# A change to a kernel

A Trainium2 kernel in raw Bass. Each change is traced through the code before it is run; then its result is given, and at the end why.

## The inputs

From the reference program:

~~~python
D_MODEL = 2048
BATCH = 1
SEQ = 256
DEPTH = 2
D_CONV = 512
D_HGRN = 768
D_RET = 768
D_MIX = D_CONV + D_HGRN + D_RET
CONV_WIDTH = 31
HGRN_HEAD_DIM = 128
HGRN_HEADS = D_HGRN // HGRN_HEAD_DIM
RET_HEAD_DIM = 128
RET_HEADS = D_RET // RET_HEAD_DIM
CHUNK = 64
D_FF = 4 * D_MODEL
ROPE_BASE = 10000.0
LN_EPS = 1e-5
DEEPNORM_ALPHA = (2.0 * DEPTH) ** 0.25
DEEPNORM_BETA = (8.0 * DEPTH) ** -0.25
SPLITS = (D_CONV, D_CONV,
          D_HGRN, D_HGRN, D_HGRN, D_HGRN,
          D_RET, D_RET, D_RET, D_RET)
D_IN = sum(SPLITS)
HEAD_DIM = 128
GRID_W = 64
NA_HEADS = 6
NA_WIN_H = 8
NA_WIN_W = 16
DN_HEADS = 6
DN_CONV = 5
DN_CHUNK = 64
MEM_HEADS = 4
MEM_LEN = 256
DIFF_HEADS = 6
DIFF_VDIM = 2 * HEAD_DIM
Q_BLOCK = 128
ROPE_THETA = 10000.0
EPS = 1e-6
N_EVEN = (DEPTH + 1) // 2
N_ODD = DEPTH // 2
NA_W = NA_HEADS * HEAD_DIM
DN_W = DN_HEADS * HEAD_DIM
MEM_W = MEM_HEADS * HEAD_DIM
DIFF_W = DIFF_HEADS * DIFF_VDIM
MIX_W = NA_W + DN_W + MEM_W
def setup_inputs(seed=0):
    out = dict(first_inputs(seed))
    for name, value in second_inputs(seed + 1).items():
        if name != "x":
            out[name + "_2"] = value
    return out
def setup_inputs(seed=0):
    import zlib
    import numpy as np
    out = dict(_drawn_inputs(seed))
    spreads = {}
    factors = {'b_dw': 5.812,
     'conv_ln_g': 8.0,
     'conv_ln_b': 8.0,
     'hgrn_lb': 8.0,
     'hgrn_norm_g': 8.0,
     'ret_gn_g': 8.0,
     'ret_gn_b': 8.0,
     'mem_norm_g_2': 8.0,
     'na_q_norm_2': 8.0,
     'na_k_norm_2': 8.0,
     'na_rpb_2': 8.0,
     'dn_dt_bias_2': 8.0,
     'dn_out_norm_2': 3.271,
     'e_mem_q_norm_2': 8.0,
     'e_mem_k_norm_2': 8.0,
     'df_q_norm_2': 7.211,
     'df_k_norm_2': 8.0,
     'df_subln_2': 12.714,
     'o_mem_q_norm_2': 8.0,
     'o_mem_k_norm_2': 8.0}
    for name, (base, spread) in spreads.items():
        noise = np.random.default_rng([zlib.crc32(name.encode()), seed]).standard_normal(out[name].shape)
        drawn = base * np.exp(spread * noise) if base else spread * noise
        out[name] = __import__('jax').numpy.asarray(drawn.astype(out[name].dtype))
    for name, factor in factors.items():
        out[name] = (out[name] * factor).astype(out[name].dtype)
    return out
~~~

## The kernel

This version passes the check below. Parts that the changes do not touch are left out, as marked.

~~~python
import math
import numpy as np
import concourse.bass as bass
from concourse import mybir
F32 = mybir.dt.float32
F32R = mybir.dt.float32r
I32 = mybir.dt.int32
ACT = mybir.ActivationFunctionType
ALU = mybir.AluOpType
AX_X = mybir.AxisListType.X
P = 128
SEQ = 256
# ... lines 13 to 17 left out
DEPTH = 2
# ... lines 19 to 22 left out
CONV_C = 512
CONV_W = 31
D_IN = 2 * CONV_C + 8 * HW
LN_EPS = 1e-5
EPS = 1e-6
ALPHA = (2.0 * DEPTH) ** 0.25
# ... lines 29 to 31 left out
class Count:
    def __init__(self, sem, made=0):
        self.sem = sem
        self.made = self.first = made
        self.seen = {}
    def up(self, n=1):
        self.made += n
        return self.sem, n
    def now(self):
        return self.sem, self.made
    def next(self, who, n=1):
        self.seen[who] = self.seen.get(who, self.first) + n
        return self.sem, self.seen[who]
# ... lines 45 to 82 left out
def set_up(nc, dram, out):
# ... lines 84 to 86 left out
    def sb(name, address, shape, dtype=F32):
        size = 4 * int(np.prod(shape[1:]))
        return nc.alloc_sbuf_tensor_at("sb_" + name, shape, dtype, offset=base + address)
# ... lines 90 to 94 left out
    k.sb, k.sb_small = sb, small
    K = 1024
# ... lines 97 to 128 left out
    k.t1 = t0 + 5 * K
    k.t2 = t0 + 21 * K
    k.ps_unit = nc.alloc_psum_tensor("ps_unit", [P, 2, TT, NC], F32)
    k.ps = nc.alloc_psum_tensor("ps_mix", [P, 4, NC], F32)
    def count(*names):
        return (Count(nc.alloc_semaphore(name)) for name in names)
    def later(made, *earlier):
        for old in earlier:
            k.taken_over.append((old, made))
        return (Count(old.sem, made) for old in earlier)
    k.count, k.later, k.taken_over = count, later, []
# ... lines 140 to 151 left out
    k.consts_in, k.x_in, k.row_in, k.eps_set, k.turn_source = count("consts_in", "x_in", "row_in", "eps_set", "turn_source")
    k.turned, k.turn_hi, k.turn_lo, k.pos_in, k.angles = count("turned", "turn_hi", "turn_lo", "pos_in", "angles")
    k.rotary, k.aggregated, k.root, k.normed, k.dve_step = count("rotary", "aggregated", "root", "normed", "dve_step")
    k.act_step, k.pool_step, k.stored = count("act_step", "pool_step", "stored")
# ... lines 156 to 233 left out
        self.done, self.blocks = 0, units * BLOCKS
# ... lines 235 to 262 left out
def residual(dve, k, b0, u, chunk):
    wait_unit(dve, k, b0, u)
    cols = bass.ds(chunk * NC, NC)
    k.nc.vector.tensor_tensor(k.x[:, :, cols], k.x[:, :, cols], k.ps_unit[:, u % 2],
                              ALU.add).then_inc(k.evacuated, BLOCKS)
    dve.wait_ge(k.evacuated, b0 + (u + 3) * BLOCKS)
    for t in range(TT):
        last = k.nc.vector.bn_stats(k.stats[:, t, bass.ds(chunk, 1), :].rearrange("p c s -> p (c s)"), k.x[:, t, cols])
# ... lines 271 to 318 left out
def dve_layer_norm(dve, k, units, done, run=no_blocks, after=no_step):
# ... lines 320 to 323 left out
        last = v.bn_aggr(k.mv[:, t, :], k.stats[:, t].rearrange("p c s -> p (c s)"))
# ... lines 325 to 330 left out
    for c in range(D // NC):
# ... lines 332 to 338 left out
        for t in range(TT):
            last = v.scalar_tensor_tensor(k.x[:, t, cols], k.x[:, t, cols], k.rstd[:, t:t + 1], k.shift[:, cols],
                                          ALU.mult, ALU.add)
# ... lines 342 to 375 left out
    done = layer * FF_GROUPS * 4
# ... lines 377 to 414 left out
    done = layer * FF_GROUPS * 4
# ... lines 416 to 442 left out
    done = layer * FF_GROUPS * 4
# ... lines 444 to 454 left out
    done = layer * FF_GROUPS * 4
# ... lines 456 to 458 left out
        for u in range(FF_UNITS):
            for j in range(4, 8):
                dve_split(dve, k, b0, u * BLOCKS + j)
                if between:
                    between(u, j - 4)
            if 1 <= u <= 4:
                dve.wait_ge(k.f_hi_ready, n + u)
                part = slice(4 * (u - 1), 4 * u)
                k.nc.vector.tensor_tensor(k.f_lo[:, part, :], turned_unit(k, u - 1), k.f_hi[:, part, :].bitcast(F32),
                                          ALU.subtract).then_inc(k.f_lo_ready, 1)
            for j in range(8, 12):
                if u >= 4 and j == 11:
                    residual(dve, k, b0, u, u - 4)
                dve_split(dve, k, b0, u * BLOCKS + j)
                if between:
                    between(u, j - 4)
    with dve.Fori(0, FF_GROUPS - 1 if between else FF_GROUPS) as q:
        group(q)
    if between:
        group(FF_GROUPS - 1, between)
CA, CG = 0, CONV_C
HQ, HF, HI, HG = (2 * CONV_C + n * HW for n in range(4))
RQ, RK, RV, RG = (2 * CONV_C + (4 + n) * HW for n in range(4))
LEVELS = 7
# ... lines 483 to 488 stand in the diff
        at = P * kt if kt < 4 else HQ + P * (kt - 4) if kt < 10 else RQ + P * (kt - 10)
        return k.proj[:, t, at:at + P]
    return tile
def first_buffers(k):
    K = 1024
    w, t1, t2 = k.scratch, k.t1, k.t2
    k.conv_rows = k.sb("conv_rows", t1, [CONV_W + 1, CONV_C])
    k.conv_gain = k.sb("conv_gain", t1 + 2 * K, [P, CONV_C])
# ... lines 497 to 502 stand in the diff
    k.h_d0 = k.sb("h_d0", t1 + 6 * K, [P, n])
    k.h_s = k.sb("h_s", t2, [P, 3 * HEADS, P])
    k.h_lf = k.sb("h_lf", t2, [P, n])
    k.h_lb_rows = k.sb("h_lb_rows", t2 + 6 * K, [DEPTH, HW])
    k.h_gain = k.sb("h_gain", t2 + 9 * K, [P, HW])
    k.h_d1 = k.sb("h_d1", t2 + 12 * K, [P, n])
    k.h_k, k.h_q = k.proj[:, :, HF:HF + HW], k.proj[:, :, HQ:HQ + HW]
    k.h_lb = k.sb_small("h_lb", [P, HEADS, DEPTH])
    k.h_log = k.sb_small("h_log", [P, 4, HEADS])
    k.h_ms = k.sb_small("h_ms", [P, TT * HEADS])
    k.conv_stats = k.sb_small("conv_stats", [P, TT, 6])
    k.conv_mv = k.sb_small("conv_mv", [P, TT, 2])
    k.conv_rstd = k.sb_small("conv_rstd", [P, TT])
    k.mem = k.sb("mem", t2, [P, TT, D])
    k.mem_gain = k.sb("mem_gain", k.p0 + 48 * K, [P, D])
    k.mem_stats = k.sb_small("mem_stats", [P, TT, D // NC, 6])
    k.mem_mv = k.sb_small("mem_mv", [P, TT, 2])
    k.mem_root = k.sb_small("mem_root", [P, TT])
    k.r_s = k.sb("r_s", t2, [P, HEADS, 3 * P])
    k.r_mask = k.sb("r_mask", t2 + 9 * K, [P, HEADS, SEQ])
    k.r_gain = k.sb("r_gain", t2 + 15 * K, [P, HW])
    k.r_shift = k.sb("r_shift", t1, [P, HW])
    k.r_work = k.sb("r_work", t1 + 12 * K, [P, 2, HEADS, HALF])
    k.r_stats = k.sb_small("r_stats", [P, TT * HEADS, 6])
# ... lines 527 to 532 stand in the diff
    k.conv_root, k.conv_linear, k.conv_done, k.h_fT, k.h_f_read = \
        count("conv_root", "conv_linear", "conv_done", "h_fT", "h_f_read")
    k.h_kx, k.h_key, k.h_qT, k.h_query, k.h_cumulated = count("h_kx", "h_key", "h_qT", "h_query", "h_cumulated")
    k.h_o, k.h_square, k.h_msq, k.h_root, k.h_gated = count("h_o", "h_square", "h_msq", "h_root", "h_gated")
    k.r_roped, k.r_rope_free, k.r_qT, k.r_q, k.r_kT = count("r_roped", "r_rope_free", "r_qT", "r_q", "r_kT")
    k.r_k, k.r_o, k.r_var, k.r_root, k.r_key_roped = count("r_k", "r_o", "r_var", "r_root", "r_key_roped")
    k.conv_tap, k.h_rel, k.h_decay, k.h_factors, k.h_scores = count("conv_tap", "h_rel", "h_decay", "h_factors", "h_scores")
    k.h_score_kept, k.r_scores, k.r_kept, k.conv_rows_in, k.conv_norm_in = \
        count("h_score_kept", "r_scores", "r_kept", "conv_rows_in", "conv_norm_in")
    k.h_gain_in, k.h_mask_in, k.r_rows_in, k.h_lb_in, k.h_softplus = \
        count("h_gain_in", "h_mask_in", "r_rows_in", "h_lb_in", "h_softplus")
    k.h_softplus2, k.h_delta, k.h_lb_log, k.h_lbT = count("h_softplus2", "h_delta", "h_lb_log", "h_lbT")
def head_view(ap):
    return ap.rearrange("p (h s) -> p h s", h=HEADS)
def in_halves(buffer):
    return buffer[:].rearrange("p (x n) -> p x n", x=2)
def tile_of(halves, n):
    x, n = divmod(n, HEADS)
    return halves[:, x, n * P:(n + 1) * P]
def head_of(halves, h):
    x, h = divmod(h, HEADS // 2)
    return halves[:, x, h * SEQ:(h + 1) * SEQ]
def level_mask(k, n):
    return k.proj[:, n // 4, CG + n % 4 * P:CG + (n % 4 + 1) * P]
def dve_positions(dve, k):
    v = k.nc.vector
    def step(ins):
        ins.then_inc(*k.dve_step.up())
        dve.wait_ge(*k.dve_step.now())
    dve.wait_ge(k.pos_in.sem, 32)
    step(v.tensor_copy(k.pos_f[:], k.pos_i[:]))
    for t in range(TT):
        last = v.tensor_scalar(k.cos[:, t, :], k.inv_freq[:], k.pos_f[:, t:t + 1], None, ALU.mult)
# ... lines 566 to 568 left out
    step(v.tensor_scalar(k.turns[:], k.turns[:], near, None, ALU.add))
    step(v.tensor_scalar(k.turns[:], k.turns[:], near, None, ALU.subtract))
    first, second = 6.28125, 2029 / 2.0 ** 20
    for part in (first, second, 2 * math.pi - first - second):
        step(v.scalar_tensor_tensor(k.cos[:], k.turns[:], -part, k.cos[:], ALU.mult, ALU.add))
    pi = 3.1415925
    step(v.tensor_scalar(k.sin[:], k.cos[:], pi, -pi, ALU.min, ALU.max))
    step(v.tensor_scalar(k.cos[:], k.cos[:], math.pi / 2, None, ALU.add))
    step(v.tensor_scalar(k.turns[:], k.cos[:], math.pi, -2 * math.pi, ALU.is_gt, ALU.mult))
    step(v.tensor_tensor(k.cos[:], k.cos[:], k.turns[:], ALU.add))
# ... lines 579 to 583 left out
def pool_first_rows(pool, k, l):
    d = k.dram
    with k.nc.allow_non_contiguous_dma(reason="short rows"):
        pool.dma_start(k.conv_rows[0:CONV_W, :], d["w_dw"][l]).then_inc(*k.conv_rows_in.up(16))
        pool.dma_start(k.conv_rows[CONV_W:CONV_W + 1, :], d["b_dw"][l:l + 1, :]).then_inc(*k.conv_rows_in.up(16))
        pool.dma_start(k.conv_gain[:], d["conv_ln_g"][l].partition_broadcast(P)).then_inc(*k.conv_norm_in.up(16))
        pool.dma_start(k.conv_shift[:], d["conv_ln_b"][l].partition_broadcast(P)).then_inc(*k.conv_norm_in.up(16))
        pool.dma_start(k.h_gain[:], d["hgrn_norm_g"][l].partition_broadcast(P)).then_inc(*k.h_gain_in.up(16))
        if l:
            pool.dma_start(k.h_lb_rows[:], d["hgrn_lb"]).then_inc(*k.h_lb_in.up(16))
    k.nc.gpsimd.memset(k.conv_u[:, :, 0:CONV_W - 1], 0.0).then_inc(*k.conv_pad.up())
    pool.wait_ge(*k.conv_gated.next("pool"))
    masks = d["c_levels"].rearrange("p (n t) -> p n t", n=LEVELS)
    for t, first, end in ((0, 0, 4), (1, 4, LEVELS)):
        to = k.proj[:, t, CG:CG + (end - first) * P].rearrange("p (n i) -> p n i", n=end - first)
        pool.dma_start(to, masks[:, first:end, :]).then_inc(*k.h_mask_in.up(16))
def act_conv(act, k, l, run):
    a = k.nc.scalar
    act.wait_ge(*run.evacuated(0))
    cg = k.proj[:, :, CG:CG + CONV_C]
    a.activation(cg, cg, ACT.Sigmoid).then_inc(*k.conv_gate.up())
    run(28)
    act_hgrn_gates(act, k, l, run)
    upto(run, 40 + LATE * l)
    act.wait_ge(*k.conv_var.next("act"))
    a.activation(k.conv_rstd[:], k.conv_mv[:, :, 1], ACT.Sqrt, bias=k.eps[:, 0:1]).then_inc(*k.conv_root.up())
    run(2)
# ... lines 611 to 616 stand in the diff
    for c in range(4):
        last = k.nc.tensor.transpose(k.ps[:, 0, c * 32:(c + 1) * 32], k.conv_rows[:, c * P:(c + 1) * P],
                                     k.ident[0:CONV_W + 1, 0:CONV_W + 1])
    last.then_inc(*k.conv_weights.up())
    pe.wait_ge(*k.conv_gated.next("pe"))
    for c in range(4):
        for t in range(TT):
            last = k.nc.tensor.transpose(k.ps[:, 1 + c // 2, (c % 2) * SEQ + t * P:(c % 2) * SEQ + (t + 1) * P],
                                         k.proj[:, t, CA + c * P:CA + (c + 1) * P], k.ident)
    last.then_inc(*k.conv_turned.up())
    run(22)
    pe.wait_ge(*k.conv_tap.next("pe", 1))
# ... lines 629 to 635 stand in the diff
    last.then_inc(*k.conv_back.up())
def dve_conv(dve, k, l, run):
    v = k.nc.vector
    ca = k.proj[:, :, CA:CA + CONV_C]
    dve.wait_ge(*k.conv_gate.next("dve"))
    v.tensor_tensor(ca, ca, k.proj[:, :, CG:CG + CONV_C], ALU.mult).then_inc(*k.conv_gated.up())
    run(5)
    dve.wait_ge(*k.conv_weights.next("dve"))
    v.tensor_copy(k.conv_w[:], k.ps[:, 0, 0:P].rearrange("p (c k) -> p c k", c=4)).then_inc(*k.dve_step.up())
    dve.wait_ge(*k.conv_turned.next("dve"))
    v.tensor_copy(k.conv_u[:, :, CONV_W - 1:CONV_T],
                  k.ps[:, 1:3, :].rearrange("p b (a s) -> p (b a) s", a=2)).then_inc(*k.dve_step.up())
    dve.wait_ge(*k.conv_pad.next("dve"))
# ... lines 649 to 660 stand in the diff
        dve_hgrn_gates(dve, k, l, tap)
    run(3 + LATE * l)
    dve.wait_ge(*k.conv_back.next("dve"))
    for t in range(TT):
        v.bn_stats(k.conv_stats[:, t, :], k.ps[:, 1 + t, :]).then_inc(*k.dve_step.up())
    dve.wait_ge(*k.dve_step.now())
    for t in range(TT):
        last = v.bn_aggr(k.conv_mv[:, t, :], k.conv_stats[:, t, :])
    last.then_inc(*k.conv_var.up())
    dve.wait_ge(*k.conv_norm_in.next("dve", 32))
    dve.wait_ge(*k.conv_var.now())
    for t in range(TT):
        v.scalar_tensor_tensor(k.proj[:, t, CA:CA + CONV_C], k.ps[:, 1 + t, :], k.conv_mv[:, t, 0:1], k.conv_gain[:],
                               ALU.subtract, ALU.mult).then_inc(*k.dve_step.up())
    run(2)
    dve.wait_ge(*k.conv_root.next("dve"))
    v.reciprocal(k.conv_rstd[:], k.conv_rstd[:]).then_inc(*k.dve_step.up())
    dve.wait_ge(*k.dve_step.now())
    for t in range(TT):
        y = k.proj[:, t, CA:CA + CONV_C]
        last = v.scalar_tensor_tensor(y, y, k.conv_rstd[:, t:t + 1], k.conv_shift[:], ALU.mult, ALU.add)
    last.then_inc(*k.conv_linear.up())
def hgrn_turn(k, at):
    for h in range(HEADS):
# ... lines 685 to 688 left out
def pe_hgrn_gates(pe, k, l, run):
    if l:
        pe.wait_ge(*k.h_lb_in.next("pe", 16))
        for h in range(HEADS):
            last = k.nc.tensor.transpose(k.ps[:, 3, h * DEPTH:(h + 1) * DEPTH], k.h_lb_rows[:, h * P:(h + 1) * P],
                                         k.ident[0:DEPTH, 0:DEPTH])
# ... lines 695 to 697 left out
def pe_hgrn(pe, k, l, run):
    tensor = k.nc.tensor
    upto(run, 43 + LATE * l)
# ... lines 701 to 710 left out
        else:
            run(3)
            left = right = in_halves((k.h_d0, k.h_d1)[level % 2])
            pe.wait_ge(*k.h_factors.next("pe"))
            pe.wait_ge(*k.h_score_kept.next("pe"))
        for n in range(HEADS if level == LEVELS else 2 * HEADS):
            s, t = (2 * n, 2 * n + 1) if level == LEVELS else (n, n)
            last = tensor.matmul(scores[:, n, :], tile_of(left, s), tile_of(right, t), start=True, stop=True)
        last.then_inc(*k.h_scores.up())
    run(2)
    pe.wait_ge(*k.h_score_kept.next("pe"))
    pe.wait_ge(*run.evacuated(5))
    for t in range(TT):
        for h in range(HEADS):
            o = scores[:, t * HEADS + h, :]
            v = slice(HI + h * HD, HI + (h + 1) * HD)
            last = tensor.matmul(o, k.h_s[:, TT * h + t, :], k.proj[:, t, v], start=True, stop=t == 0)
            if t:
                last = tensor.matmul(o, k.h_s[:, TT * HEADS + h, :], k.proj[:, 0, v], start=False, stop=True)
    last.then_inc(*k.h_o.up())
def act_hgrn_gates(act, k, l, run):
    a = k.nc.scalar
    def step(ins):
        ins.then_inc(*k.act_step.up())
# ... lines 735 to 740 stand in the diff
        act.wait_ge(*k.h_lb_log.next("act"))
# ... lines 742 to 748 stand in the diff
    else:
        act.wait_ge(*k.h_delta.next("act"))
# ... lines 751 to 757 stand in the diff
    a = k.nc.scalar
    act.wait_ge(*run.evacuated(2))
    a.activation(k.h_q, k.h_q, ACT.Silu).then_inc(*k.h_qsilu.up())
    upto(run, 43 + LATE * l)
    for level in range(LEVELS + 1):
        run(3)
        d = (k.h_d0, k.h_d1)[level % 2]
        act.wait_ge(*k.h_rel.next("act"))
        a.activation(d[:], d[:], ACT.Exp).then_inc(*k.h_decay.up())
    run(2)
    act.wait_ge(*run.evacuated(6))
    hg = k.proj[:, :, HG:HG + HW]
    a.activation(hg, hg, ACT.Sigmoid).then_inc(*k.h_gate.up())
    run(4)
    act.wait_ge(*k.h_o.next("act"))
    a.activation(k.h_d0[:].rearrange("p (b s) -> p b s", b=3), k.ps[:, 0:3, :], ACT.Square).then_inc(*k.h_square.up())
    run(2)
    act.wait_ge(*k.h_msq.next("act"))
    a.activation(k.h_ms[:], k.h_ms[:], ACT.Sqrt, scale=1.0 / HD, bias=k.eps[:, 0:1]).then_inc(*k.h_root.up())
def pool_hgrn(pool, k):
    g = k.nc.gpsimd
    pool.wait_ge(*k.h_cumulated.next("pool"))
    for level in range(LEVELS + 1):
        half = 128 if level == LEVELS else 64 >> level
        blocks = HEADS * SEQ // (2 * half)
        if level >= 2:
            pool.wait_ge(*k.h_scores.next("pool", 2 if level == 2 else 1))
        c = k.h_cum[:].rearrange("p (b x s) -> p b x s", b=blocks, x=2)
        d = (k.h_d0, k.h_d1)[level % 2][:].rearrange("p (b x s) -> p b x s", b=blocks, x=2)
        middle = c[:, :, 0, half - 1:half].to_broadcast([P, blocks, half])
        g.tensor_tensor(d[:, :, 0, :], middle, c[:, :, 0, :], ALU.subtract)
        if level == LEVELS:
            last = g.tensor_copy(d[:, :, 1, :], c[:, :, 1, :])
        else:
            last = g.tensor_tensor(d[:, :, 1, :], c[:, :, 1, :], middle, ALU.subtract)
        last.then_inc(*k.h_rel.up())
    k.h_scores.next("pool", 2)
def pool_hgrn_gate(pool, k):
    g = k.nc.gpsimd
    hg = k.proj[:, :, HG:HG + HW]
    pool.wait_ge(*k.h_gain_in.next("pool", 16))
    pool.wait_ge(*k.h_gate.next("pool"))
    g.tensor_tensor(hg, hg, k.h_gain[:].unsqueeze(1).to_broadcast([P, TT, HW]), ALU.mult).then_inc(*k.h_gated.up())
def dve_hgrn_gates(dve, k, l, tap):
    v = k.nc.vector
    def step(ins):
        ins.then_inc(*k.dve_step.up())
# ... lines 805 to 811 stand in the diff
        if l:
            dve.wait_ge(*k.h_lbT.next("dve"))
            step(v.tensor_copy(k.h_lb[:], k.ps[:, 3, 0:HEADS * DEPTH].rearrange("p (h n) -> p h n", h=HEADS)))
            v.tensor_tensor(delta, k.h_lb[:, :, 1], k.h_lb[:, :, 0], ALU.subtract).then_inc(*k.h_lb_log.up())
    elif tap == 26:
# ... lines 817 to 822 stand in the diff
            v.scalar_tensor_tensor(log_lb, delta, 0.0, work, ALU.min, ALU.subtract)
            step(v.tensor_scalar(log_1m, delta, 0.0, -1.0, ALU.max, ALU.mult))
            step(v.tensor_tensor(log_1m, log_1m, work, ALU.subtract))
            v.tensor_scalar(log_lb, log_lb, LOG_LB_MAX, None, ALU.min)
            step(v.tensor_scalar(log_1m, log_1m, LOG_1M_LB_MIN, None, ALU.max))
            step(v.tensor_tensor(delta, log_1m, log_lb, ALU.subtract))
            for h in range(HEADS):
                last = v.tensor_scalar(head_view(k.h_lf[:])[:, h, :], head_view(k.h_lf[:])[:, h, :], delta[:, h:h + 1], None,
                                       ALU.add)
            last.then_inc(*k.h_delta.up())
def dve_hgrn(dve, k, l, run):
    v = k.nc.vector
    def step(ins):
        ins.then_inc(*k.dve_step.up())
        dve.wait_ge(*k.dve_step.now())
    f = k.ps[:, 0:3, :].rearrange("p b s -> p (b s)")
    dve.wait_ge(*k.conv_linear.now())
    if l:
        log_lb = k.h_log[:, 0, :]
        dve.wait_ge(*k.h_softplus2.next("dve"))
        step(v.tensor_scalar(k.h_lf[:], k.h_lf[:], 0.0, None, ALU.max))
        for h in range(HEADS):
            last = v.scalar_tensor_tensor(head_view(k.h_lf[:])[:, h, :], head_view(k.h_d1[:])[:, h, :],
                                          log_lb[:, h:h + 1], head_view(k.h_lf[:])[:, h, :], ALU.add, ALU.add)
        step(last)
# ... lines 848 to 851 left out
    v.tensor_tensor_scan(k.h_cum[:], k.h_d0[:], k.h_lf[:], 0.0, ALU.mult, ALU.add).then_inc(*k.h_cumulated.up())
    upto(run, 44 + LATE * l)
# ... lines 854 to 867 left out
    def keep(level):
        dve.wait_ge(*k.h_scores.next("dve"))
        kept = k.h_s[:, 0:2 * HEADS, :]
        if level < 0:
            ins = v.tensor_tensor(kept, scores, k.ident.unsqueeze(1).to_broadcast([P, 2 * HEADS, P]), ALU.mult)
        elif level == LEVELS:
            ins = v.tensor_copy(k.h_s[:, 2 * HEADS:, :], scores[:, 0:HEADS, :])
        else:
            mask = level_mask(k, level).unsqueeze(1).to_broadcast([P, 2 * HEADS, P])
# ... lines 877 to 887 left out
    v.tensor_reduce(k.h_ms[:], k.h_d0[:].rearrange("p (n e) -> p n e", e=HD), AX_X, ALU.add).then_inc(*k.h_msq.up())
# ... lines 889 to 895 left out
    for t in range(TT):
        yt = head_view(k.proj[:, t, HQ:HQ + HW])
        last = v.tensor_tensor(yt, yt, k.h_ms[:, t * HEADS:(t + 1) * HEADS].unsqueeze(2).to_broadcast([P, HEADS, HD]),
# ... lines 899 to 904 left out
def upto(run, n):
    run(max(min(n, run.blocks) - run.done, 0))
def pool_rotate(pool, k, at):
    g = k.nc.gpsimd
    def step(ins):
        ins.then_inc(*k.pool_step.up())
        pool.wait_ge(*k.pool_step.now())
    for t in range(TT):
        x = k.proj[:, t, at:at + HW].rearrange("p (h x s) -> p h x s", h=HEADS, x=2)
        x1, x2 = x[:, :, 0, :], x[:, :, 1, :]
        cos, sin = (a[:, t, :].unsqueeze(1).to_broadcast([P, HEADS, HALF]) for a in (k.cos, k.sin))
# ... lines 916 to 921 left out
        last = g.tensor_tensor(x2, x2, w1, ALU.add)
        step(last)
def pool_retention(pool, k, l):
    d = k.dram
    pool_hgrn_gate(pool, k)
    pool.wait_ge(k.rotary.sem, 1)
# ... lines 928 to 936 left out
def pe_retention(pe, k, l, run):
# ... lines 938 to 945 left out
    upto(run, 78 + LATE * l)
# ... lines 947 to 949 left out
    upto(run, 82 + LATE * l)
# ... lines 951 to 953 left out
    upto(run, 84 + LATE * l)
    pe.wait_ge(*k.r_k.next("pe"))
    for h in range(HEADS):
        if h == 4:
            upto(run, 86 + LATE * l)
# ... lines 959 to 964 left out
    upto(run, 88 + LATE * l)
# ... lines 966 to 978 left out
def act_retention(act, k, l, run):
# ... lines 980 to 984 left out
    upto(run, 79 + LATE * l)
    act.wait_ge(*k.r_qT.next("act"))
    keep(RQ, 0).then_inc(*k.r_q.up())
    upto(run, 83 + LATE * l)
    act.wait_ge(*k.r_kT.next("act"))
    keep(RK, 3).then_inc(*k.r_k.up())
    upto(run, 91 + LATE * l)
# ... lines 992 to 997 left out
def dve_retention(dve, k, l, run):
    v = k.nc.vector
    def step(ins):
        ins.then_inc(*k.dve_step.up())
        dve.wait_ge(*k.dve_step.now())
    v.memset(k.r_rstd[:], 0.0).then_inc(*k.r_rope_free.up())
    upto(run, 85 + LATE * l)
    dve.wait_ge(*k.r_rows_in.next("dve", 48))
    for h in range(HEADS):
        if h == 4:
            upto(run, 87 + LATE * l)
# ... lines 1009 to 1012 left out
    upto(run, 89 + LATE * l)
# ... lines 1014 to 1016 left out
        last = v.bn_stats(k.r_stats[:, n, :], o[:, n, :])
    step(last)
    for n in range(TT * HEADS):
        last = v.bn_aggr(k.r_mv[:, n, :], k.r_stats[:, n, :])
    last.then_inc(*k.r_var.up())
    upto(run, 92 + LATE * l)
# ... lines 1023 to 1033 left out
    step(v.tensor_tensor(y, y, k.r_gain[:].unsqueeze(1).to_broadcast([P, TT, HW]), ALU.mult))
    upto(run, 94 + LATE * l)
    step(v.tensor_tensor(y, y, k.r_shift[:].unsqueeze(1).to_broadcast([P, TT, HW]), ALU.add))
# ... lines 1037 to 1064 left out
def second_buffers(k):
    K = 1024
    w, t1 = k.scratch, k.t1
# ... lines 1068 to 1134 left out
    k.o_tables = k.sb("o_tables", t1, [P, 2, 4, TT, HALF])
    k.o_work = k.sb("o_work", t1 + 4 * K, [P, 2, 2, DIFF_MAPS, HALF])
    k.o_lam_rows = k.sb("o_lam_rows", t1 + 4 * K, [P, 2, 2, HD])
    k.o_gain = k.sb("o_gain", t1 + 10 * K, [P, 4, HD])
    k.o_rope = k.sb("o_rope", t1 + 16 * K, [P, TT, 2, HALF])
    k.o_junk = k.sb("o_junk", t1 + 12 * K, [P, 2, TT, 2 * HD])
    k.o_junk_heads = k.o_junk[:].rearrange("p x t (a e) -> p (x t a) e", a=2)
    assert free >= 3 * m
    count, later = k.count, k.later
    k.mem_in, k.gw_in, k.even_rows_in, k.dn_pairs_in = \
        count("mem_in", "gw_in", "even_rows_in", "dn_pairs_in")
    k.o_rows_in, k.dn_tv, k.dn_vs_kept, k.dn_s_done, k.dn_s_kept = \
        count("o_rows_in", "dn_tv", "dn_vs_kept", "dn_s_done", "dn_s_kept")
    k.dn_ks, k.dn_ks_kept, k.dn_qs_done, k.dn_qs_kept, k.dn_tv2 = \
        count("dn_ks", "dn_ks_kept", "dn_qs_done", "dn_qs_kept", "dn_tv2")
    k.dn_v2_kept, k.dn_o, k.dn_o_kept, k.dn_osq, k.dn_oms = count("dn_v2_kept", "dn_o", "dn_o_kept", "dn_osq", "dn_oms")
    k.dn_oroot, = count("dn_oroot")
    k.square_sum, k.rms_root, k.gw_hi_ready, k.gw_lo_ready, k.gates_done = \
        later(DEPTH, k.conv_pad, k.conv_gate, k.h_gate, k.h_qsilu, k.r_gate)
    k.gates_kept, k.even_gated = later(DEPTH, k.conv_weights, k.conv_gated)
    k.att_scaled, k.att_gainT, k.att_gained, k.na_tableT, k.na_table_kept = \
        later(DEPTH, k.conv_root, k.conv_linear, k.conv_done, k.h_fT, k.h_f_read)
    k.na_toeplitz, k.na_bias_kept, k.att_turned, k.att_turn_kept, k.at_s = \
        later(DEPTH, k.h_kx, k.h_key, k.h_qT, k.h_query, k.h_cumulated)
    k.at_max, k.at_e, k.at_t, k.at_c, k.at_o = later(DEPTH, k.h_o, k.h_square, k.h_msq, k.h_root, k.h_gated)
# ... lines 1160 to 1166 stand in the diff
    k.dn_beta_done, k.dn_g_done, k.dn_cums, k.dn_cum_kept, k.dn_tri_g = \
        count("dn_beta_done", "dn_g_done", "dn_cums", "dn_cum_kept", "dn_tri_g")
    k.dn_row, k.dn_rel, k.dn_decay, k.dn_decay_masked, k.dn_kk = \
        count("dn_row", "dn_rel", "dn_decay", "dn_decay_masked", "dn_kk")
    k.dn_qk_kept, k.dn_off_ready, k.dn_m_done, k.dn_m_kept, k.dn_up_done = \
        count("dn_qk_kept", "dn_off_ready", "dn_m_done", "dn_m_kept", "dn_up_done")
    k.dn_up_kept, k.dn_rows_kept, k.dn_pad, k.dn_it_done, k.dn_it_kept = \
        count("dn_up_kept", "dn_rows_kept", "dn_pad", "dn_it_done", "dn_it_kept")
    k.dn_e, = count("dn_e")
    k.o_tables_done, k.o_lam_sums, k.o_lam_exp, k.o_queries, k.o_keys = \
        later(1, k.dn_tv, k.dn_vs_kept, k.dn_s_done, k.dn_s_kept, k.dn_ks)
    k.o_gate_done, k.o_turned, k.o_turn_kept, k.d_s = \
        later(1, k.dn_ks_kept, k.dn_qs_done, k.dn_qs_kept, k.dn_tv2)
    k.d_max, k.d_e, k.d_a, k.d_t, k.d_c = later(1, k.dn_o, k.dn_o_kept, k.dn_osq, k.dn_oms, k.dn_oroot)
    k.d_o, k.d_sq, k.d_y, k.o_root = count("d_o", "d_sq", "d_y", "o_root")
    k.o_scaled, k.heads_rooted = count("o_scaled", "heads_rooted")
    return free
def act_rms(act, k, src, junk):
    for t in range(TT):
        last = k.nc.scalar.activation(junk[:, t, :], src[:, t, :], ACT.Square, accum_out=k.ss[:, t, 0:1])
    last.then_inc(*k.square_sum.up())
    act.wait_ge(*k.square_sum.now())
    k.nc.scalar.activation(k.ss[:, :, 1], k.ss[:, :, 0], ACT.Sqrt, scale=1.0 / D, bias=k.eps[:, 1:2])\
        .then_inc(*k.rms_root.up())
def dve_mean_square(dve, k, units):
# ... lines 1192 to 1195 left out
        last = v.bn_aggr(k.mv[:, t, :], k.stats[:, t].rearrange("p c s -> p (c s)"))
# ... lines 1197 to 1200 left out
    v.tensor_tensor(k.ss[:, :, 0], k.ss[:, :, 0], k.mv[:, :, 1], ALU.add).then_inc(*k.aggregated.up())
# ... lines 1202 to 1205 left out
def dve_rms(dve, k, src, dst, gain, run=no_blocks, after=no_step):
# ... lines 1207 to 1218 left out
def dve_memory(dve, k):
    v = k.nc.vector
    def step(ins):
        ins.then_inc(*k.dve_step.up())
        dve.wait_ge(*k.dve_step.now())
    def between(u, j):
# ... lines 1225 to 1232 left out
        elif (u, j) == (2, 0):
# ... lines 1234 to 1237 left out
            v.tensor_tensor(k.mem_root[:], k.mem_root[:], k.mem_mv[:, :, 1], ALU.add).then_inc(*k.aggregated.up())
        elif (u, j) == (3, 4):
            dve.wait_ge(*k.root.next("dve"))
            step(v.reciprocal(k.mem_root[:], k.mem_root[:]))
        elif u == 4:
# ... lines 1243 to 1246 left out
        elif u == 5:
            dve_turn_bank(dve, k, j)
    return between
def act_memory(act, k):
    def between(u, j):
# ... lines 1252 to 1254 left out
        elif u == 5:
# ... lines 1256 to 1296 left out
def pe_attention(pe, k, maps, arrays, run=no_blocks, apart=0):
# ... lines 1298 to 1335 left out
def act_attention(act, k, maps, arrays, run=no_blocks, apart=0):
# ... lines 1337 to 1361 left out
def dve_attention(dve, k, maps, arrays, run=no_blocks, apart=0):
# ... lines 1363 to 1374 left out
    for n in range(len(maps) + 2):
        run(apart)
        if n < len(maps):
# ... lines 1378 to 1380 left out
            if bias is not None:
                v.tensor_tensor(att_s[:, n % 2], scores, bias, ALU.add).then_inc(*k.dve_step.up())
# ... lines 1383 to 1415 left out
def act_squares(act, k, run, buffer, at, n, first, junk):
    for h in range(0, n, 4):
        for t in range(TT):
            act.wait_ge(k.act_step.sem, k.act_step.made - 1)
# ... lines 1420 to 1434 left out
def scale_heads(k, buffer, at, n, first, t):
    heads = buffer[:, t, at:at + n * HD].rearrange("p (n d) -> p n d", n=n)
    return k.nc.vector.tensor_tensor(heads, heads, k.head_ss[:, t, first:first + n].unsqueeze(2).to_broadcast([P, n, HD]),
                                     ALU.mult)
def act_even_inputs(act, k, run):
    a = k.nc.scalar
    def step(ins):
        ins.then_inc(*k.act_step.up())
        act.wait_ge(*k.act_step.now())
# ... lines 1444 to 1480 left out
        last = a.activation(k.dn_sq[:, t, :], k.proj[:, t, DQ:DQ + 2 * HW], ACT.Square)
    last.then_inc(*k.dn_squared.up())
    run(3)
    act.wait_ge(*k.dn_summed.next("act"))
# ... lines 1485 to 1502 left out
        last = tensor.transpose(k.ps[:, 3, c * DN_TAPS:(c + 1) * DN_TAPS], k.dn_rows[:, c * P:(c + 1) * P],
                                k.ident[0:DN_TAPS, 0:DN_TAPS])
# ... lines 1505 to 1559 left out
def dve_even_inputs(dve, k, run):
    v = k.nc.vector
    def step(ins):
        ins.then_inc(*k.dve_step.up())
        dve.wait_ge(*k.dve_step.now())
# ... lines 1565 to 1567 left out
    step(v.tensor_tensor(k.dn_x[:, :, DIRS:], k.dn_x[:, :, DIRS:], k.dn_shift[:].unsqueeze(1).to_broadcast([P, TT, DIRS]),
                         ALU.add))
# ... lines 1570 to 1572 left out
    step(v.scalar_tensor_tensor(k.dn_sp[:], k.dn_x[:], 0.0, k.dn_sp[:], ALU.max, ALU.add))
    v.tensor_tensor(k.dn_beta[:], k.dn_x[:, :, 0:DIRS], k.dn_sp[:, :, 0:DIRS], ALU.subtract).then_inc(*k.dn_lnb.up())
    v.scalar_tensor_tensor(k.dn_g[:], k.dn_sp[:, :, DIRS:], -1.0, k.dn_rate[:].unsqueeze(1).to_broadcast([P, TT, DIRS]),
# ... lines 1576 to 1582 left out
    sem, done = k.dn_tap.now()
    for part in range(3):
        run(6 + THIRD * part - run.done)
        dve.wait_ge(*k.dn_turn_kept.next("dve", 6 if part else 3))
        for tap in range(DN_TAPS):
            for x in range(HEADS):
                c, n = part * HEADS + x, tap * HEADS + x
                u, y, w = k.dn_u[:, x, tap:tap + SEQ], k.dn_y[:, x, :], k.dn_w[:, c, tap:tap + 1]
                if tap == 0:
                    ins = v.tensor_scalar(y, u, w, None, ALU.mult)
                else:
                    dve.wait_ge(sem, done + HEADS * (DN_TAPS * part + tap - 1) + x + 1)
                    ins = v.scalar_tensor_tensor(y, u, w, y, ALU.mult, ALU.add)
# ... lines 1596 to 1609 left out
    for t in range(TT):
        last = v.tensor_reduce(k.head_ss[:, t, 0:DIRS], k.dn_sq[:, t, :].rearrange("p (n e) -> p n e", n=DIRS), AX_X, ALU.add)
    last.then_inc(*k.dn_summed.up())
# ... lines 1613 to 1617 left out
        last = scale_heads(k, k.proj, DQ, DIRS, 0, t)
# ... lines 1619 to 1626 left out
        last = v.tensor_scalar(k.att_gain[:, n:n + 1], k.att_gain[:, n:n + 1], k.att_gain[:, n + 1:n + 2], HD ** -0.5,
                               ALU.mult, ALU.mult)
# ... lines 1629 to 1631 left out
    for half in range(2):
        run(1)
        dve.wait_ge(*k.na_toeplitz.next("dve"))
        for first in range(0, BIAS_ROUND, BIAS_PER_BANK):
# ... lines 1636 to 1638 left out
            for t in range(TT):
                for r in range(2):
                    part = slice(r * GRID, (r + 1) * GRID)
                    a = GRID_ROWS - 1 - (2 * t + r)
                    window = k.na_window[part, keys].unsqueeze(1).unsqueeze(1).to_broadcast([GRID, HEADS, GRID_ROWS, n])
                    last = v.tensor_tensor(k.na_bias[part, :, t, :, keys], src[part, :, a:a + GRID_ROWS, :], window, ALU.add)
# ... lines 1645 to 1651 left out
        last = scale_heads(k, k.proj, MQ, MEM_HEADS, E_MQ, t)
# ... lines 1653 to 1702 left out
def pool_delta(pool, k):
# ... lines 1704 to 1713 left out
    for t in range(TT):
        if t:
            pool.wait_ge(*k.dn_row.next("pool"))
        for dr, tri in ((0, k.tri), (1, k.tri_t)):
            last = g.tensor_tensor(k.dn_rhs[:, dirs(dr), :], tri.unsqueeze(1).to_broadcast([P, HEADS, P]),
                                   k.dn_g[:, t, dirs(dr)].unsqueeze(2).to_broadcast([P, HEADS, P]), ALU.mult)
        last.then_inc(*k.dn_tri_g.up())
        pool.wait_ge(*k.dn_decay.next("pool"))
        for dr, tri in ((0, k.tri), (1, k.tri_t)):
            last = g.tensor_tensor(k.dn_dec[:, dirs(dr), :], k.dn_dec[:, dirs(dr), :],
                                   tri.unsqueeze(1).to_broadcast([P, HEADS, P]), ALU.mult)
# ... lines 1725 to 1728 left out
    for n in reversed(range(LEVELS)):
        for t in range(TT):
            if (n, t) == (LEVELS - 1, 1):
                pool.wait_ge(*k.dn_up_kept.next("pool", 1))
            elif (n, t) == (LEVELS - 2, 0):
                pool.wait_ge(*k.dn_up_kept.next("pool", 1))
            elif (n, t) != (LEVELS - 1, 0):
                pool.wait_ge(*k.dn_m_done.next("pool", 3))
            g.tensor_tensor(k.dn_off[:], k.dn_a[:, t], pair_mask(k, n).unsqueeze(1).to_broadcast([P, DIRS, P]),
# ... lines 1738 to 1768 left out
def pe_delta(pe, k):
# ... lines 1770 to 1788 left out
        for x, which in ((0, 1), (2, 0)):
# ... lines 1790 to 1797 left out
    def group(count, kept, g, left, right, turn=False):
# ... lines 1799 to 1808 left out
        last.then_inc(*count.up())
        readers[banks % 4] = kept.next("issued")
        banks += 1
    for n in reversed(range(LEVELS)):
        for t in range(TT):
# ... lines 1814 to 1826 left out
            if n > 0:
# ... lines 1828 to 1831 left out
                inverse_kept[t] = k.dn_it_kept.sem, k.dn_it_kept.seen["issued"]
# ... lines 1833 to 1858 left out
def dve_delta(dve, k):
    v = k.nc.vector
    def step(ins):
        ins.then_inc(*k.dve_step.up())
        dve.wait_ge(*k.dve_step.now())
# ... lines 1864 to 1869 left out
    for t in range(TT):
        dve.wait_ge(*k.dn_row.next("dve"))
        step(v.tensor_tensor(k.dn_dec[:], rows, k.dn_cum[:, t, :].unsqueeze(2).to_broadcast([P, DIRS, P]), ALU.subtract))
# ... lines 1873 to 1885 left out
    for n in reversed(range(LEVELS)):
        for t in range(TT):
            if n == LEVELS - 1:
                dve.wait_ge(*k.dn_off_ready.next("dve"))
                v.tensor_tensor(k.dn_rows_t[:, t], k.ident.unsqueeze(1).to_broadcast([P, DIRS, P]), k.dn_off[:],
# ... lines 1891 to 1902 left out
    def by_token(to, scale, tile):
        for d in range(2):
            last = v.tensor_tensor(to[:, dirs(d), :], out[:, dirs(d), :],
                                   scale[:, tile(d), dirs(d)].unsqueeze(2).to_broadcast([P, HEADS, HD]), ALU.mult)
# ... lines 1907 to 1913 left out
        last = v.tensor_tensor(k.dn_r[:, dirs(d), :], heads_of(k.proj[:, 1 - d, DV:DV + HW]), k.dn_r[:, dirs(d), :],
                               ALU.subtract)
# ... lines 1916 to 1922 left out
    for t in range(TT):
        last = v.tensor_tensor(k.dn_a[:, t, dirs(0), :], out[:, t * HEADS:(t + 1) * HEADS, :], k.dn_qs[:, dirs(1 - t), :],
                               ALU.add)
    last.then_inc(*k.dn_o_kept.up())
    dve.wait_ge(*k.dn_osq.next("dve"))
    for t in range(TT):
        last = v.tensor_reduce(k.dn_ms[:, t, :], k.dn_a[:, t, dirs(1), :], AX_X, ALU.add)
# ... lines 1930 to 1932 left out
    for t in range(TT):
        o = k.dn_a[:, t, dirs(0), :]
        step(v.tensor_tensor(o, o, k.dn_ms[:, t, :].unsqueeze(2).to_broadcast([P, HEADS, HD]), ALU.mult))
        step(v.tensor_tensor(o, o, k.dn_norm[:].unsqueeze(1).to_broadcast([P, HEADS, HD]), ALU.mult))
        gate = heads_of(k.proj[:, t, DG:DG + HW])
        ins = v.tensor_tensor(gate, gate, o, ALU.mult)
# ... lines 1939 to 1964 left out
def rotate_in_place(own, k, which, at, step, tiles=range(TT), run=no_blocks):
    for t in tiles:
        x = k.proj[:, t, at:at + DIFF_W].rearrange("p (n x s) -> p n x s", n=DIFF_MAPS, x=2)
        x1, x2 = x[:, :, 0, :], x[:, :, 1, :]
        a, b, c, d = (k.o_tables[:, which, n, t, :].unsqueeze(1).to_broadcast([P, DIFF_MAPS, HALF]) for n in range(4))
# ... lines 1970 to 1977 left out
        last = own.tensor_tensor(x2, x2, w1, ALU.add)
# ... lines 1979 to 1982 left out
def pool_odd_attention(pool, k):
    def step(ins):
        ins.then_inc(*k.pool_step.up())
        pool.wait_ge(*k.pool_step.now())
    pool.wait_ge(*k.o_tables_done.next("pool"))
    pool.wait_ge(*k.o_scaled.next("pool"))
    rotate_in_place(k.nc.gpsimd, k, 1, OK, step, tiles=(1,)).then_inc(*k.o_keys.up())
# ... lines 1990 to 1996 left out
def act_odd_attention(act, k, run):
# ... lines 1998 to 2025 left out
    for n in range(HEADS + 2):
# ... lines 2027 to 2043 left out
        if n >= 2:
            if n >= 4:
                act.wait_ge(k.d_sq.sem, k.d_sq.made - 1)
# ... lines 2047 to 2069 left out
def pe_odd_attention(pe, k, run):
# ... lines 2071 to 2075 left out
    pe.wait_ge(k.o_turn_kept.sem, k.o_turn_kept.first + MEM_HEADS)
# ... lines 2077 to 2119 left out
def dve_odd_attention(dve, k, run):
    v = k.nc.vector
    def step(ins):
        ins.then_inc(*k.dve_step.up())
        dve.wait_ge(*k.dve_step.now())
# ... lines 2125 to 2128 left out
    for which in range(2):
        for n, (x, part) in enumerate(((0, 0), (1, 1), (1, 0), (0, 1))):
            gain = k.o_gain[:, which, part * HALF:(part + 1) * HALF].unsqueeze(1).to_broadcast([P, TT, HALF])
# ... lines 2132 to 2136 left out
    v.tensor_reduce(k.lam[:, 0:2], pairs[:, :, 0, :], AX_X, ALU.add).then_inc(*k.o_lam_sums.up())
# ... lines 2138 to 2141 left out
        last = scale_heads(k, k.proj, MQ, MEM_HEADS, SS_MQ, t)
    step(last)
    for t in range(TT):
        mem_q = k.proj[:, t, MQ:MQ + MW].rearrange("p (n d) -> p n d", n=MEM_HEADS)
        last = v.tensor_tensor(mem_q, mem_q, k.o_mem_gain[:].unsqueeze(1).to_broadcast([P, MEM_HEADS, HD]), ALU.mult)
# ... lines 2147 to 2149 left out
    step(v.tensor_scalar(k.lam[:, 2:3], k.lam[:, 2:3], LAM_INIT, None, ALU.add))
# ... lines 2151 to 2158 left out
    rotate_in_place(v, k, 0, OQ, step, run=run).then_inc(*k.o_queries.up())
# ... lines 2160 to 2164 left out
    rotate_in_place(v, k, 1, OK, step, tiles=(0,), run=run).then_inc(*k.o_keys.up())
    run(71 - run.done)
    for n in range(HEADS + 2):
# ... lines 2168 to 2186 left out
        if n >= 2:
            h = n - 2
            dve.wait_ge(*k.d_sq.next("dve"))
            v.tensor_tensor(k.proj[:, :, OV + h * 2 * HD:OV + (h + 1) * 2 * HD], k.ps[:, 3, :].rearrange("p (t e) -> p t e", t=TT),
                            k.o_subln[:].unsqueeze(1).to_broadcast([P, TT, 2 * HD]), ALU.mult).then_inc(*k.d_y.up())
# ... lines 2192 to 2209 left out
CONV_UNITS = 2 * CONV_C // NC
# ... lines 2211 to 2213 left out
FIRST_SUMS = DEPTH * (OUT_UNITS + FF_GROUPS * OUT_UNITS)
# ... lines 2215 to 2221 left out
def two_blocks_kernel(nc, dram, out):
# ... lines 2223 to 2226 left out
    with nc.Block() as block:
        @block.sync
        def _(sp):
            sp.dma_start(k.square[:], d["c_square"].rearrange("p (a b) -> p a b", a=4)).then_inc(*k.consts_in.up(16))
            sp.dma_start(k.x[:], tokens(d["x"][0])).then_inc(*k.x_in.up(16))
            for l in range(DEPTH):
# ... lines 2233 to 2235 left out
            sp_units(sp, k, d["e_w_mem_kv_2"][0], MEM_UNITS // 2)
            sp_units(sp, k, d["o_w_mem_kv_2"][0], MEM_UNITS // 2)
            sp_units(sp, k, d["e_w_in_2"][0], DELTA_UNITS, DQ)
            for at in EVEN_COLUMNS:
                sp_unit(sp, k, d["e_w_in_2"][0], 0, k.block0["sp"], 0, at if at < MQ else at + W_MEM - MQ)
                k.block0["sp"] += BLOCKS
            sp_units(sp, k, d["e_w_out_2"][0], OUT_UNITS)
            sp_units(sp, k, d["o_w_in_2"][0], IN_UNITS - ODD_UNITS, MQ)
            sp_units(sp, k, d["o_w_in_2"][0], ODD_UNITS)
            sp_units(sp, k, d["o_w_out_2"][0], OUT_UNITS)
            for c in range(OUT_UNITS):
                sp.wait_ge(k.stats_ready, FIRST_SUMS + OUT_UNITS + c + 1)
                cols = slice(c * NC, (c + 1) * NC)
                sp.dma_start(tokens(k.out[0])[:, :, cols], k.x[:, :, cols]).then_inc(*k.stored.up(16))
            sp.wait_ge(*k.stored.now())
        @block.gpsimd
        def _(pool):
            pool.sem_inc(k.relu2_ready, 2)
            nc.gpsimd.memset(k.eps[:, 0:1], LN_EPS)
            nc.gpsimd.memset(k.eps[:, 1:2], EPS).then_inc(*k.eps_set.up())
            with nc.allow_non_contiguous_dma(reason="positions"):
                pool.dma_start(k.pos_i[:], d["positions"].rearrange("a (t p) -> p (a t)", p=P)).then_inc(*k.pos_in.up(16))
            pool.dma_start(k.inv_freq[:], d["c_inv_freq"][0].partition_broadcast(P)).then_inc(*k.pos_in.up(16))
            for l in range(DEPTH):
# ... lines 2260 to 2265 stand in the diff
                pool_rows(pool, k, d["ln1_g"][l], d["ln1_b"][l])
                pool.wait_ge(*k.turned.next("pool", BLOCKS))
                pool_rows(pool, k, d["ln2_g"][l], d["ln2_b"][l])
                if l == DEPTH - 1:
                    pool.dma_start(k.mem[:], tokens(d["mem_2"][0])).then_inc(*k.mem_in.up(16))
                    pool.dma_start(k.mem_gain[:], d["mem_norm_g_2"].partition_broadcast(P)).then_inc(*k.mem_in.up(16))
                k.block0["pool"] += (IN_UNITS + OUT_UNITS) * BLOCKS
                pool_feed_forward(pool, k, l)
            pool.wait_ge(*k.normed.next("pool", BLOCKS))
            pool_rows(pool, k, d["e_ln_g_2"][0])
            with nc.allow_non_contiguous_dma(reason="24 columns"):
                gates = d["e_w_in_2"][0].rearrange("(kt p) n -> p kt n", p=P)[:, :, W_GATES:W_GATES + DN_GATES]
                pool.dma_start(k.gw_raw[:], gates).then_inc(*k.gw_in.up(16))
            pool.wait_ge(*k.turned.next("pool", 2 * BLOCKS))
            pool_even_rows(pool, k)
            pool_delta(pool, k)
            pool.wait_ge(*k.turned.next("pool", BLOCKS))
            pool_rows(pool, k, d["o_ln_g_2"][0])
            pool.wait_ge(*k.turned.next("pool", BLOCKS))
            pool_odd_rows(pool, k)
            pool_odd_attention(pool, k)
        @block.scalar
        def _(act):
            for c in range(HI_SLOTS):
                act_split(act, k, 0, c)
            act.wait_ge(*k.eps_set.next("act"))
            for l in range(DEPTH):
# ... lines 2293 to 2304 left out
                act_feed_forward(act, k, l, act_memory(act, k) if l == DEPTH - 1 else None)
                if l < DEPTH - 1:
# ... lines 2307 to 2331 left out
        def _(dve):
# ... lines 2333 to 2340 left out
            for l in range(DEPTH):
# ... lines 2342 to 2355 left out
                dve_feed_forward(dve, k, l, dve_memory(dve, k) if l == DEPTH - 1 else None)
                if l < DEPTH - 1:
# ... lines 2358 to 2382 left out
        def _(pe):
# ... lines 2384 to 2386 left out
            for l in range(DEPTH):
# ... lines 2388 to 2393 left out
                pe_feed_forward(pe, k, l, x_tile(k), pe_memory(pe, k) if l == DEPTH - 1 else None)
# ... lines 2395 to 2405 left out
    for old, made in k.taken_over:
        assert old.made == made, old.sem
# ... lines 2408 to 2424 left out
~~~

## The check

Each version is built for the chip and then run in the instruction-level simulator with its race detector on. The run must end, and the outputs must be finite and agree with the reference within bounds. A version can fail by a data race, a semaphore race, a deadlock, NaN or inf, wrong values, a read of memory that it has not written, or a refusal by the build. The simulator fills memory that was never written with NaN and refuses most reads of bytes that still belong to an earlier tile.

## Change 1, to the kernel above

~~~diff
--- before.py
+++ after.py
@@ -483,6 +483,7 @@
 LOG_LB_MAX = math.log(1 - 1e-6)
 LOG_1M_LB_MIN = math.log(1e-6)
 CONV_T = CONV_W - 1 + SEQ
+DVE_CONV = CONV_C // P - 1
 LATE = 4
 def first_mix_tile(k):
     def tile(kt, t):
@@ -497,6 +498,7 @@
     k.conv_shift = k.sb("conv_shift", t1 + 4 * K, [P, CONV_C])
     k.conv_u = k.sb("conv_u", t1 + 6 * K, [P, CONV_C // P, CONV_T])
     k.conv_y = k.sb("conv_y", t1 + 11 * K, [P, CONV_C // P, SEQ])
+    k.conv_work = k.sb("conv_work", t1, [P, 2, SEQ])
     k.conv_w = k.sb("conv_w", t1 + 15 * K, [P, CONV_C // P, CONV_W + 1])
     n = HEADS * SEQ
     k.h_cum = k.sb("h_cum", t1, [P, n])
@@ -527,6 +529,7 @@
     k.r_mv = k.sb_small("r_mv", [P, TT * HEADS, 2])
     k.r_rstd = k.sb_small("r_rstd", [P, TT * HEADS])
     count = k.count
+    k.conv_pool, = count("conv_pool")
     k.conv_pad, k.conv_gate, k.h_gate, k.h_qsilu, k.r_gate = count("conv_pad", "conv_gate", "h_gate", "h_qsilu", "r_gate")
     k.conv_weights, k.conv_gated, k.conv_turned, k.conv_back, k.conv_var = \
         count("conv_weights", "conv_gated", "conv_turned", "conv_back", "conv_var")
@@ -611,6 +614,27 @@
     act.wait_ge(*k.conv_linear.next("act"))
     ca = k.proj[:, :, CA:CA + CONV_C]
     a.activation(ca, ca, ACT.Silu).then_inc(*k.conv_done.up())
+def pool_conv(pool, k):
+    g = k.nc.gpsimd
+    def step(ins):
+        ins.then_inc(*k.pool_step.up())
+        pool.wait_ge(*k.pool_step.now())
+    def weight(n):
+        return k.conv_w[:, DVE_CONV, n:n + 1].to_broadcast([P, SEQ])
+    y = k.conv_y[:, DVE_CONV, :]
+    pool.wait_ge(*k.conv_tap.next("pool"))
+    k.conv_tap.next("pool", DVE_CONV * CONV_W - 1)
+    step(g.tensor_tensor(y, k.conv_u[:, DVE_CONV, 0:SEQ], weight(0), ALU.mult))
+    g.tensor_tensor(k.conv_work[:, 1, :], k.conv_u[:, DVE_CONV, 1:1 + SEQ], weight(1), ALU.mult)
+    step(g.tensor_tensor(y, y, weight(CONV_W), ALU.add))
+    for tap in range(1, CONV_W):
+        if tap + 1 < CONV_W:
+            g.tensor_tensor(k.conv_work[:, (tap + 1) % 2, :], k.conv_u[:, DVE_CONV, tap + 1:tap + 1 + SEQ], weight(tap + 1),
+                            ALU.mult)
+        last = g.tensor_tensor(y, y, k.conv_work[:, tap % 2, :], ALU.add)
+        if tap + 1 < CONV_W:
+            step(last)
+    last.then_inc(*k.conv_pool.up())
 def pe_conv(pe, k, l, run):
     run(4)
     pe.wait_ge(*k.conv_rows_in.next("pe", 32))
@@ -629,7 +653,8 @@
     pe_hgrn_gates(pe, k, l, run)
     upto(run, 38 + LATE * l)
     pe.wait_ge(*k.h_kx.next("pe"))
-    pe.wait_ge(*k.conv_tap.next("pe", 4 * CONV_W - 1))
+    pe.wait_ge(*k.conv_tap.next("pe", DVE_CONV * CONV_W - 1))
+    pe.wait_ge(*k.conv_pool.next("pe"))
     for t in range(TT):
         for c in range(4):
             last = k.nc.tensor.transpose(k.ps[:, 1 + t, c * P:(c + 1) * P], k.conv_y[:, c, t * P:(t + 1) * P], k.ident)
@@ -649,12 +674,12 @@
     dve.wait_ge(*k.dve_step.now())
     sem, done = k.conv_tap.now()
     for tap in range(CONV_W):
-        for c in range(4):
+        for c in range(DVE_CONV):
             u, y = k.conv_u[:, c, tap:tap + SEQ], k.conv_y[:, c, :]
             if tap == 0:
                 ins = v.tensor_scalar(y, u, k.conv_w[:, c, 0:1], k.conv_w[:, c, CONV_W:CONV_W + 1], ALU.mult, ALU.add)
             else:
-                dve.wait_ge(sem, done + 4 * (tap - 1) + c + 1)
+                dve.wait_ge(sem, done + DVE_CONV * (tap - 1) + c + 1)
                 ins = v.scalar_tensor_tensor(y, u, k.conv_w[:, c, tap:tap + 1], y, ALU.mult, ALU.add)
             ins.then_inc(*k.conv_tap.up())
         run(1)
@@ -735,6 +760,7 @@
         act.wait_ge(*k.act_step.now())
     act.wait_ge(*k.h_f_read.next("act"))
     step(a.activation(k.h_d1[:].rearrange("p (b s) -> p b s", b=3), k.ps[:, 0:3, :], ACT.Abs))
+    run(1)
     step(a.activation(k.h_d1[:], k.h_d1[:], ACT.Exp, scale=-1.0))
     a.activation(k.h_d1[:], k.h_d1[:], ACT.Ln, bias=1.0).then_inc(*k.h_softplus.up())
     if l:
@@ -742,7 +768,7 @@
         step(a.activation(k.h_log[:, 3, :], k.h_log[:, 2, :], ACT.Abs))
         step(a.activation(k.h_log[:, 3, :], k.h_log[:, 3, :], ACT.Exp, scale=-1.0))
         a.activation(k.h_log[:, 3, :], k.h_log[:, 3, :], ACT.Ln, bias=1.0).then_inc(*k.h_softplus.up())
-    upto(run, 32)
+    upto(run, 34)
     act.wait_ge(*k.h_kx.next("act"))
     if l == 0:
         a.activation(k.h_k, k.h_k, ACT.Exp).then_inc(*k.h_key.up())
@@ -751,7 +777,9 @@
         for h in range(HEADS):
             last = a.activation(head_of(k.h_k, h), head_of(k.h_k, h), ACT.Exp, bias=k.h_log[:, 1, h:h + 1])
         last.then_inc(*k.h_key.up())
+        run(1)
         step(a.activation(k.h_d1[:], k.h_lf[:], ACT.Abs))
+        run(1)
         step(a.activation(k.h_d1[:], k.h_d1[:], ACT.Exp, scale=-1.0))
         a.activation(k.h_d1[:], k.h_d1[:], ACT.Ln, bias=1.0).then_inc(*k.h_softplus2.up())
 def act_hgrn(act, k, l, run):
@@ -805,7 +833,7 @@
         dve.wait_ge(*k.dve_step.now())
     f = k.ps[:, 0:3, :].rearrange("p b s -> p (b s)")
     log_lb, log_1m, delta, work = (k.h_log[:, n, :] for n in range(4))
-    if tap == 21:
+    if tap == 22:
         dve.wait_ge(*k.h_fT.next("dve"))
         v.tensor_scalar(k.h_lf[:], f, 0.0, None, ALU.min)
         v.tensor_scalar(k.h_k, f.rearrange("p (x n) -> p x n", x=2), 0.0, None, ALU.max).then_inc(*k.h_f_read.up())
@@ -817,6 +845,7 @@
         dve.wait_ge(*k.h_f_read.now())
         dve.wait_ge(*k.h_softplus.next("dve"))
         step(v.tensor_tensor(k.h_lf[:], k.h_lf[:], k.h_d1[:], ALU.subtract))
+    elif tap == 27:
         v.scalar_tensor_tensor(k.h_k, k.h_k, -1.0, in_halves(k.h_d1), ALU.mult, ALU.subtract).then_inc(*k.h_kx.up())
         if l:
             dve.wait_ge(*k.h_softplus.next("dve"))
@@ -1160,7 +1189,7 @@
     k.at_y, k.dn_wT, k.dn_w_kept, k.dn_turned, k.dn_turn_kept = \
         later(DEPTH, k.r_roped, k.r_rope_free, k.r_qT, k.r_q, k.r_kT)
     k.dn_tap, k.dn_silu, k.dn_squared = later(DEPTH, k.r_k, k.r_o, k.r_var)
-    k.dn_summed, = later(DEPTH * 4 * CONV_W, k.conv_tap)
+    k.dn_summed, = later(DEPTH * DVE_CONV * CONV_W, k.conv_tap)
     k.dn_rooted, k.dn_scaled, k.dn_qkT = later(DEPTH * (LEVELS + 1), k.h_rel, k.h_decay, k.h_factors)
     k.dn_qkT_kept, k.dn_abs = later(DEPTH * (LEVELS + 2), k.h_scores, k.h_score_kept)
     k.dn_soft, k.dn_lnb = later(DEPTH * HEADS, k.r_scores, k.r_kept)
@@ -2260,6 +2289,7 @@
                 if l:
                     pool.wait_ge(*k.turned.next("pool", BLOCKS))
                 pool_first_rows(pool, k, l)
+                pool_conv(pool, k)
                 pool_hgrn(pool, k)
                 pool_retention(pool, k, l)
                 pool.wait_ge(*k.turned.next("pool", BLOCKS if l else 2 * BLOCKS))
~~~

### Trace

1. The diff in order.
- `DVE_CONV` = 512//128 - 1 = 3.
- `conv_work` [P,2,256] fp32 goes at `t1`.
- There is a new semaphore, `conv_pool`.
- New `pool_conv` takes channel group 3 on GpSimd, in SBUF.
- `pe_conv` waits for 92 further `conv_tap` counts and one `conv_pool`.
- The `dve_conv` loop runs over 3 groups.
- `act_hgrn_gates` gains `run(1)` calls, and `upto` 32 becomes 34.
- `dve_hgrn_gates` moves tap 21 to 22, and the `h_kx` part of tap 26 to 27.
- The `dn_summed` base becomes `DEPTH * DVE_CONV * CONV_W`.
- The Pool block calls `pool_conv` between `pool_first_rows` and `pool_hgrn`.

2. Bytes of `conv_work`: 2*256*4 = 2048, so it covers t1 to t1+2K. `conv_rows` also sits at `t1`, with 512*4 = 2048 bytes per partition. `conv_gain` starts at t1+2K and is untouched. Can Pool overwrite `conv_rows` before PE has read it? PE's last transpose of it raises `conv_weights`. DVE waits on that before copying `conv_w`, then waits `dve_step.now()`, then issues tap 0, which raises `conv_tap`. Pool's first instruction follows `conv_tap.next("pool")`. The chain is complete and it closes.

3. The later user of those bytes is `h_cum` at `t1` (6 KiB), written by the DVE scan after `dve.wait_ge(*k.conv_linear.now())`. `conv_linear` follows `conv_back`, which PE raises only after `pe.wait_ge(*k.conv_pool.next("pe"))`. `conv_pool` is on Pool's last read of `conv_work`. In layer 1 the next write is the `conv_rows` DMA, then Pool again. The earlier layer's `r_shift` at `t1` was already replaced by that DMA, so `conv_work` adds no earlier reader.

4. Inputs of group 3. `conv_u[:, 3, 0:30]` comes from Pool's memset, `conv_u[:, 3, 30:286]` from the DVE copy out of PSUM, `conv_w` from a DVE copy. DVE waits `conv_pad` and `dve_step.now()` ahead of its first tap, so `conv_tap` >= 1 covers all three. Weight columns: `conv_rows` has 32 rows and row 31 is the bias, so `weight(CONV_W)` reads column 31 of 32, which the transpose wrote. The last read of `conv_u` is 30:286, which ends exactly at `CONV_T` = 30+256.

5. Pool's arithmetic by hand. Start: y = u0*w0, stepped; work[1] = u1*w1; y += bias, stepped.
- Tap 1: work[0] = u2*w2, y += work[1], stepped.
- Tap 2: work[1] = u3*w3, y += work[0], stepped.
- Tap 15: work[0] = u16*w16, y += work[1].
- Tap 29: work[0] = u30*w30, y += work[1], stepped.
- Tap 30: no product, y += work[0], and one `then_inc` on `conv_pool`.
All 31 taps and the bias enter once.

6. Does an unincremented product race with its reader? The product into work[1] is issued ahead of the stepped bias add, and its reader is issued after the wait on that add. The Trainium skill's GPSIMD page says the Pool queue is per-core FIFO in effect: core k serves the same 16 partitions and begins N+1 after its share of N. Its warning is about partitions another core wrote; here every access stays in its own partitions. In addition, a full semaphore wait on a later instruction stands between product and reader. The reverse hazard, tap 2 writing work[1] after tap 1 read it, is covered by tap 1's step.

7. Operands: fp32 `tensor_tensor` with all operands in SBUF, `[P,1]` slices broadcast to [P,256]. `pool_hgrn` broadcasts a one-element last dim the same way on the same engine. PSUM is not touched, which is the limit the skill gives GpSimd.

8. `conv_tap` counts. DVE raises 3*31 = 93 per layer. Its own wait at (tap, c) is done + 3(tap-1)+c+1, which is the increment of (tap-1, c): tap 1, c 0 waits 1; tap 30, c 2 waits 90. PE takes 1 + 92 = 93. Pool takes 1, then a bookkeeping 92, so layer 1 waits for 94. The end value is 186 = `DEPTH * DVE_CONV * CONV_W`, so the `taken_over` assertion agrees. All increments come from DVE.

9. `conv_y`. DVE writes groups 0 to 2, Pool writes group 3 at t1+14K to t1+15K. PE reads all four after both waits. `h_d0` (t1+6K to t1+12K) is named next after `conv_linear` as far as printed. `r_work` (t1+12K to t1+15K) of layer 0 is used by Pool's rotation before its next `pool_conv`.

10. Tap moves. DVE has done 5 + 23 = 28 blocks at tap 22, where it waits `h_fT`; PE issues that after run(4) and run(22), 26 blocks. ACT is at 28 when it waits `h_f_read`. Then Abs, `run(1)` to 29, Exp, Ln raise `h_softplus`. DVE reaches tap 26 at 32 blocks and waits there. Can ACT's block 29 hang on DVE? DVE already has issued 28, more than the new block asks by count. The earlier version had the same DVE position at tap 26 against ACT at 28, so the gap shrinks.

11. `upto(run, 34)` precedes ACT's wait for `h_kx`, which DVE now raises at tap 27 after 33 blocks. Is there a cycle? Between softplus and `h_kx` DVE waits on nothing that ACT issues after block 29 except weight splits. For l = 1, DVE's second `h_softplus` wait is met by an ACT instruction ahead of `upto`, and its `h_lb_log` producer is in the tap 22 branch. So DVE passes tap 27 without ACT's `h_key`. In layer 1 ACT adds two runs, to 36, still below 44.

12. Values at tap 27: `h_d1` is covered by the `h_softplus` wait at 26, `h_k` by `h_f_read.now()` there. The branch is a separate `elif` with the old condition 26 kept, and both taps are below 31, so each runs once. PSUM banks 1 and 2 are rewritten by PE after `h_kx`, which follows ACT's Abs.

13. Waits on Pool: PE stalls on `conv_pool`, while `pool_conv` needs only `conv_tap` and its own `pool_step`. `conv_pad` and the mask DMAs precede it, and `h_cumulated` follows PE's `conv_back`. There is no ring. One more semaphore is allocated; the total cannot be formed because lines are left out.

14. The forecast is a pass. The riskiest new access is Pool's write of `conv_work` over `conv_rows`, closed by `pool.wait_ge(*k.conv_tap.next("pool"))` after DVE's `conv_weights` wait. The remaining doubt is the unseen block bookkeeping and the semaphore total.

Verdict before the run: it passes the check (chance of passing: 87 in 100).

### Result

The version passed the check.

## Why change 1 passed

A near version failed with a data race:

~~~text
RaceCondition: Single-core race (core 0)
WRITE(sb_h_d1_87) without proper synchronization with prior op READ(sb_conv_work_79) which is Pool instruction #78, but this WRITE is only synchronized with Pool instructions through #14.
Prior Instruction I-2686 :  PL TensorTensor out=[dt.float32@sb_conv_y_78_set+768:[[1024, 128], [1, 256]]] in=[dt.float32@sb_conv_y_78_set+768:[[1024, 128], [1, 256]], dt.float32@sb_conv_work_79_set+256:[[512, 128], [1, 256]]] op=AluOpType.add  update:S[pool_step]++1
[cut]
~~~

From that version to this one:

~~~diff
--- before.py
+++ after.py
@@ -499,5 +499,5 @@
     k.conv_u = k.sb("conv_u", t1 + 6 * K, [P, CONV_C // P, CONV_T])
     k.conv_y = k.sb("conv_y", t1 + 11 * K, [P, CONV_C // P, SEQ])
-    k.conv_work = k.sb("conv_work", t2 + 12 * K, [P, 2, SEQ])
+    k.conv_work = k.sb("conv_work", t1, [P, 2, SEQ])
     k.conv_w = k.sb("conv_w", t1 + 15 * K, [P, CONV_C // P, CONV_W + 1])
     n = HEADS * SEQ
~~~

The riskiest choice is where `conv_work` lives, because Pool uses it while the other engines run ahead. It now stands at `t1`: 2*256*4 = 2048 bytes, t1 to t1+2K. That range belonged to `conv_rows`, which PE reads last before raising `conv_weights`. DVE waits on that count before its first tap, and Pool starts only at `pool.wait_ge(*k.conv_tap.next("pool"))`. The next writer named there is the scan into `h_cum`. It follows `conv_linear`, which DVE reaches after `conv_back`, and PE raises that only after `pe.wait_ge(*k.conv_pool.next("pe"))`. Both ends are closed.

The near version put the buffer at `t2 + 12 * K`, the start of `h_d1`. The message names a write to `sb_h_d1` against Pool's read of `sb_conv_work` at element 256, the second slot. The writer is likely ACT's `Abs`: it waits for `h_f_read`, which DVE raises at tap 22, and nothing there waits for Pool's convolution. The message agrees: synchronized with Pool only through #14, while the read is #78.

The rule comes from the message and the code: bytes may be reused only by an instruction ordered after the old reader. The pass covers the simulator only; a chip was not run.

The trace in hindsight. The forecast was right. Steps 2 and 3 decided it, following `conv_work` from its predecessor at `t1` to its successor through `conv_weights`, `conv_tap`, `conv_pool` and `conv_linear`.

Step 3 is false where it says `r_shift` "was already replaced by that DMA". `conv_rows` has `CONV_W + 1` = 32 partitions and `r_shift` has 128, so partitions 32 to 127 are not replaced by that DMA. Pool is ordered there by its wait on `turned`, and again by `conv_tap`, raised by DVE after its stepped add that reads `r_shift`.

Step 10's block counts and step 13's semaphore total rested partly on left-out lines; the pass settles both for the build and simulator.

To carry over. When work moves to another engine with a scratch buffer laid over existing bytes, check that the next writer of those bytes waits, directly or through a chain, for the new engine's last read, and compare partitions as well as byte ranges.
